# A change to a kernel

A Trainium2 kernel in raw Bass. Each change is traced through the code before it is run; then its result is given, and at the end why.

## The inputs

From the reference program:

~~~python
D_MODEL = 1024
BATCH = 1
SEQ = 256
DEPTH = 2
CHUNK = 64
N_MIXERS = 2
N_HEADS = 16
HEAD_DIM = D_MODEL // N_HEADS
IDX_HEADS = 8
IDX_DIM = 64
TOPK_MAX = 256
Q_BLOCK = 128
ATTN_SPLITS = (D_MODEL, 2 * D_MODEL, 3 * D_MODEL,
               3 * D_MODEL + IDX_HEADS * IDX_DIM,
               3 * D_MODEL + IDX_HEADS * IDX_DIM + IDX_DIM)
ATTN_PROJ = 3 * D_MODEL + IDX_HEADS * IDX_DIM + IDX_DIM + IDX_HEADS
SSM_WIDTH = D_MODEL
SSM_GROUP = 16
SSM_GROUPS = SSM_WIDTH // SSM_GROUP
SSM_STATE = 64
SSM_GROUP_BLOCK = 16
D_FF = 2816
CONV_WIDTH = 3
EPS = 1e-6
kernel_name = 'hybrid_dsa_s5_convffn_adaln'
_drawn_inputs = setup_inputs
def setup_inputs(seed: int = 0) -> dict:
    key = jax.random.key(seed)
    ks = jax.random.split(key, 24)
    f32 = jnp.float32
    n_attn = (DEPTH + 1) // 2
    n_ssm = DEPTH // 2
    G, P, GS = SSM_GROUPS, SSM_STATE, SSM_GROUP
    def nrm(k, shape, std):
        return std * jax.random.normal(k, shape, f32)
    lam_im_base = math.pi * jnp.arange(P, dtype=f32)
    return {
        'x': nrm(ks[0], (BATCH, SEQ, D_MODEL), 1.0),
        'c': nrm(ks[1], (BATCH, D_MODEL), 1.0),
        'mod_w': nrm(ks[2], (DEPTH, D_MODEL, 6 * D_MODEL), 0.5 * D_MODEL ** -0.5),
        'mod_b': nrm(ks[3], (DEPTH, 6 * D_MODEL), 0.02),
        'norm_mix_g': 1.0 + nrm(ks[4], (DEPTH, D_MODEL), 0.02),
        'norm_ffn_g': 1.0 + nrm(ks[5], (DEPTH, D_MODEL), 0.02),
        'attn_w_in': nrm(ks[6], (n_attn, D_MODEL, ATTN_PROJ), D_MODEL ** -0.5),
        'attn_w_out': nrm(ks[7], (n_attn, D_MODEL, D_MODEL), D_MODEL ** -0.5),
        'ssm_w_in': nrm(ks[8], (n_ssm, D_MODEL, SSM_WIDTH), D_MODEL ** -0.5),
        'ssm_lam_re': -0.5 + nrm(ks[9], (n_ssm, G, P), 0.01),
        'ssm_lam_im': lam_im_base + nrm(ks[10], (n_ssm, G, P), 0.01),
        'ssm_log_dt': jax.random.uniform(ks[11], (n_ssm, G), f32,
                                         minval=math.log(1e-3), maxval=math.log(1e-1)),
        'ssm_b_re': nrm(ks[12], (n_ssm, G, P, GS), (2.0 * GS) ** -0.5),
        'ssm_b_im': nrm(ks[13], (n_ssm, G, P, GS), (2.0 * GS) ** -0.5),
        'ssm_c_re': nrm(ks[14], (n_ssm, G, GS, P), 0.5),
        'ssm_c_im': nrm(ks[15], (n_ssm, G, GS, P), 0.5),
        'ssm_d': nrm(ks[16], (n_ssm, G, GS), 1.0),
        'ssm_w_glu': nrm(ks[17], (n_ssm, SSM_WIDTH, 2 * D_MODEL), SSM_WIDTH ** -0.5),
        'ffn_w_up': nrm(ks[18], (DEPTH, D_MODEL, 2 * D_FF), D_MODEL ** -0.5),
        'ffn_conv_w': nrm(ks[19], (DEPTH, CONV_WIDTH, 2 * D_FF), CONV_WIDTH ** -0.5),
        'ffn_conv_b': nrm(ks[20], (DEPTH, 2 * D_FF), 0.02),
        'ffn_w_down': nrm(ks[21], (DEPTH, D_FF, D_MODEL), D_FF ** -0.5),
        'final_g': 1.0 + nrm(ks[22], (D_MODEL,), 0.02),
    }
def setup_inputs(seed=0):
    import zlib
    import numpy as np
    out = dict(_drawn_inputs(seed))
    spreads = {}
    factors = {'norm_mix_g': 2.717,
     'norm_ffn_g': 6.643,
     'ssm_lam_re': 200.0,
     'ffn_conv_b': 7.192,
     'final_g': 24.568,
     'ssm_lam_im': 64.0,
     'ssm_log_dt': 64.0,
     'ssm_b_re': 64.0,
     'ssm_b_im': 64.0,
     'ssm_c_re': 64.0,
     'ssm_c_im': 64.0}
    for name, (base, spread) in spreads.items():
        noise = np.random.default_rng([zlib.crc32(name.encode()), seed]).standard_normal(out[name].shape)
        drawn = base * np.exp(spread * noise) if base else spread * noise
        out[name] = __import__('jax').numpy.asarray(drawn.astype(out[name].dtype))
    for name, factor in factors.items():
        out[name] = (out[name] * factor).astype(out[name].dtype)
    return out
~~~

## The kernel

This version passes the check below. Parts that the changes do not touch are left out, as marked.

~~~python
from contextlib import ExitStack
import numpy as np
import concourse.bass as bass
from concourse import mybir
from concourse.bass import ds
F32 = mybir.dt.float32
F32R = mybir.dt.float32r
ALU = mybir.AluOpType
ACT = mybir.ActivationFunctionType
AX = mybir.AxisListType
P = 128
D = 1024
KT = D // P
T = 256
HEADS, HD = 16, 64
# ... lines 16 to 21 left out
RAW, SPL = 6, 3
N_IN = 30
N_OUT = KT
# ... lines 25 to 28 left out
W_OUT = W_IN + N_IN
W_FFN0 = W_OUT + N_OUT
W_SIN = W_FFN0 + N_FFN
W_GLU = W_SIN + N_SIN
W_FFN1 = W_GLU + N_GLU
N_SLOTS = W_FFN1 + N_FFN
S_KI, S_WI, S_QI, S_Q, S_K, S_V = 0, 1, 2, 6, 14, 22
# ... lines 36 to 41 stand in the diff
TWO_PI = 6.283185307179586
ROUND = 12582912.0
C1, C2 = 6.28125, 0.0019350051879882812
# ... lines 45 to 51 left out
def build(nc, t):
    with ExitStack() as ctx:
        def sb(name, shape, dt=F32):
            return ctx.enter_context(nc.sbuf_tensor(name, shape, dt))
        def sem(name):
            return ctx.enter_context(nc.semaphore(name))
# ... lines 58 to 63 left out
        mraw = sb("mraw", [P, MS, 1024])
        gm = sb("gm", [P, 512])
        tmp8 = sb("tmp8", [P, KT * T])
# ... lines 67 to 77 left out
        modc = sb("modc", [P, 2 * 48])
        modb = sb("modb", [P, 2 * 48])
# ... lines 80 to 86 left out
        slope = sb("slope", [P, HEADS])
        epsc = sb("epsc", [P, 1])
        sides = sb("sides", [P, 2])
# ... lines 90 to 95 stand in the diff
            return a
        cur = [0]
        qkv = carve(cur, N_IN * T).rearrange("p (n t) -> p n t", n=N_IN)
# ... lines 99 to 130 left out
        kbd = mraw[:].rearrange("p a (m l n) -> p (a m) l n", m=2, l=LCH)
# ... lines 132 to 144 left out
        mslot = ([mraw[:, s, :] for s in range(MS)],
                 [tmp8[:, 0:1024], tmp8[:, 1024:2048], ffn[:, 0:1024], ffn[:, 1024:2048]])
        early = arena[:, 0:3 * MS * 1024].rearrange("p (s n) -> p s n", n=1024)
# ... lines 148 to 167 left out
        m_early = [sem(f"m_early{j}") for j in range(3 * MS)]
# ... lines 169 to 171 left out
        m_loaded = [sem(f"m_loaded{j}") for j in range(MS)]
        m_late = [sem(f"m_late{j}") for j in range(3)]
        m_odd = [sem(f"m_odd{j}") for j in range(MS)]
        hi_ready, lo_ready, slot_used = sem("hi_ready"), sem("lo_ready"), sem("slot_used")
        first_hi, first_lo, first_used = sem("first_hi"), sem("first_lo"), sem("first_used")
        ones_in = sem("ones_in")
# ... lines 178 to 183 stand in the diff
        set_up = sem("set_up")
        cond_ready = sem("cond_ready")
        prm_v, prm_a = sem("prm_v"), sem("prm_a")
# ... lines 187 to 189 left out
        act_hi, act_lo = sem("act_hi"), sem("act_lo")
# ... lines 191 to 220 left out
        def _(sp_):
            def load_w(n, i=0, free=True):
                if free:
                    sp_.wait_ge(lo_ready, n + RAW * i - RAW + 1)
                sp_.dma_start(raw[:, n % RAW, :], t["w"][n + RAW * i, :, :]).then_inc(w_loaded[n % RAW], 16)
# ... lines 226 to 232 stand in the diff
            def load_half(n, h):
                sp_.dma_start(raw_half[:, n, h, :], t["w"][n, :, 512 * h:512 * h + 512]).then_inc(
                    (w_first, w_loaded)[h][n], 16)
            def load_early(c):
                for s in range((c - 1) * MS, c * MS):
                    sp_.dma_start(early[:, s, :], t["mw"][MS + s, :, :]).then_inc(m_early[s], 16)
            for k in range(0, KT, 2):
                sp_.dma_start(x[:, k:k + 2, :], t["x"][:, k:k + 2, :]).then_inc(x_in, 16)
            load_m(0)
# ... lines 242 to 248 left out
            for dst, name in ((conv[:], "conv"), (dcol[:], "dcol"), (slope[:], "slope"), (ndist, "ndist"), (sides[:], "sides")):
                sp_.dma_start(dst, t[name]).then_inc(small_in, 16)
            load_m(4)
            with sp_.Fori(0, 4) as i:
                for n in range(RAW, 2 * RAW):
                    load_w(n, i)
            for n in range(W_OUT, W_OUT + RAW):
                load_w(n)
            def load_att(c, i=0):
                for s in range(MS):
                    sp_.wait_ge(mod_used, (c - 2 + 2 * i) * MS + s + 1)
                    sp_.dma_start(mslot[c % 2][s], t["mw"][(c + 2 * i) * MS + s, :, :]).then_inc((m_loaded, m_odd)[c % 2][s], 16)
            with sp_.Fori(0, 3) as i:
                load_att(C_ATT + 2, i)
                load_att(C_ATT + 3, i)
            load_att(C_OUT)
            for n in range(W_OUT + RAW, W_OUT + KT):
                load_w(n)
            sp_.wait_ge(pv_done, PAIRS)
            for s in range(MS):
                sp_.dma_start(late[:, s, :], t["mw"][(C_OUT + 1) * MS + s, :, :]).then_inc(m_late[0], 16)
# ... lines 270 to 282 stand in the diff
            for c in range(2):
                for s in range(MS):
                    load_w(W_GLU + RAW + 3 + MS * c + s)
                    sp_.dma_start(last[:, MS * c + s, :], t["mw"][(C_GLU + c) * MS + s, :, :]).then_inc(m_late[1 + c], 16)
            first = W_GLU + RAW + 3 + 2 * MS
            loops = (N_SLOTS - first) // RAW
            with sp_.Fori(0, loops) as i:
                for n in range(first, first + RAW):
                    load_w(n, i)
            for n in range(first + RAW * loops, N_SLOTS):
                load_w(n)
            for m in range(KT):
                sp_.wait_ge(fin_ready, m + 1)
                sp_.dma_start(t["out"][:, m, :], tmp[:, m, :]).then_inc(out_done, 16)
            sp_.wait_ge(out_done, 16 * KT)
        @block.tensor
        def _(pe):
# ... lines 300 to 304 left out
            def project(out, n, i=0, phase=None):
                pe.wait_ge(lo_ready, n + RAW * i + 1)
                for k in range(KT):
                    if phase is not None:
                        pe.wait_ge(act_lo, KT * phase + k + 1)
                    mm = three(out, n, k * P, hh[:, k, :], hl[:, k, :], k == 0, k == KT - 1)
                mm.then_inc(slot_used, 1)
# ... lines 312 to 318 stand in the diff
                        src = late[:, s, :]
                        pe.wait_ge(m_late[0], 16 * MS)
                    elif c >= C_GLU:
                        src = last[:, MS * (c - C_GLU) + s, :]
                        pe.wait_ge(m_late[1 + c - C_GLU], 16 * MS)
                    elif c >= C_FFN:
                        pe.wait_ge(m_loaded[s], 16 * (c - C_FFN // 2 + 2 * i))
                    elif c == 0:
                        pe.wait_ge(m_loaded[s], 16)
                    elif c < 4:
                        src = early[:, (c - 1) * MS + s, :]
                        pe.wait_ge(m_early[(c - 1) * MS + s], 16)
                    elif not odd:
                        pe.wait_ge(m_loaded[s], 16 * (c // 2 + i))
                    else:
                        src = mslot[1][s]
                        pe.wait_ge(m_odd[s], 16 * ((c - 3) // 2 + i))
                    for kk in range(2):
                        k = 2 * s + kk
                        j = k % 4
                        mm = pe.matmul(gv[32 * j:32 * j + 2, :], cond[:, k, 1 - odd:3 - odd],
                                       src[:, kk * 512:kk * 512 + 512], start=(k < 4 and not odd),
# ... lines 341 to 347 stand in the diff
                    if pair < 2:
                        mm = pe.matmul(misc[:, 2 * q:2 * q + 2], gm[:, q * P:(q + 1) * P], picks[:], start=True, stop=True)
                    else:
                        mm = pe.transpose(misc[:, q * P:(q + 1) * P], gm[:, q * P:(q + 1) * P], ident[:])
                mm.then_inc(cols_done, 1)
            def open_bank(bank):
                pe.matmul(bank, zrow[:, 0:P], zrow[:], start=True, stop=True, skip_group_check=True)
            def part(out, n, tiles, phase):
                pe.wait_ge(lo_ready, n + 1)
                for k in tiles:
                    pe.wait_ge(act_lo, KT * phase + k + 1)
# ... lines 359 to 361 left out
            def project_two(outs, n, phase, opened=False, tiles=range(KT)):
                pe.wait_ge(lo_ready, n + 2)
                for k in tiles:
                    pe.wait_ge(act_lo, KT * phase + k + 1)
# ... lines 366 to 372 left out
                open_bank(acc[:, 0, :])
            def open_rest():
                for b in range(1, 4):
# ... lines 376 to 382 stand in the diff
                        filler()
                    pe.wait_ge(sq_ready, KT * n + k + 1)
                    mm = pe.matmul(misc[32 * (k % 4):32 * (k % 4) + 1, T:2 * T], ones[:, 0:1], tmp[:, k, :],
# ... lines 386 to 403 left out
            def half(n, h):
                pe.wait_ge((first_lo, lo_ready)[h], n + 1)
                for kk in range(4):
                    k = 4 * h + kk
                    pe.wait_ge(act_lo, k + 1)
# ... lines 409 to 415 left out
            norm(0, 0, None)
# ... lines 417 to 422 left out
            pe.wait_ge(gm_ready, 1)
# ... lines 424 to 447 left out
            pe.wait_ge(mod_col, C_PROJ // 2)
# ... lines 449 to 468 left out
            def scores(p, a):
                pe.wait_ge(stage_ready, 6 if isinstance(p, int) and p < 2 else 3 * (p + 1))
# ... lines 471 to 481 left out
            def turn(p, a):
                pe.wait_ge(p_ready, 4 * (p + 1))
                pe.wait_ge(act_lo, KT + p)
# ... lines 485 to 488 left out
            def values(p, a):
                pe.wait_ge(tr_out, p + 1)
                pe.wait_ge(v_ready, p + 1)
                for e in range(2):
                    rows = slice(HD * e, HD * e + HD)
# ... lines 494 to 520 left out
            for p in range(5, PAIRS):
# ... lines 522 to 527 left out
                if p == PAIRS - 1:
                    part(acc[:, 1, 0:T], W_OUT + 1, range(4), 1)
# ... lines 530 to 532 left out
                if p + 2 < PAIRS:
                    gemv(C_ATT + p + 2)
            part(acc[:, 1, 0:T], W_OUT + 1, range(4, 6), 1)
# ... lines 536 to 540 left out
            norm(1, C_OUT // 2, misc[:, T:2 * T], open_rest, open_first, lambda: gemv(C_OUT))
            gemv(C_OUT + 1)
            def ffn_phase(layer, base, phase):
# ... lines 544 to 555 left out
                project_two((up[:, 0, 0:T], up[:, 0, T:2 * T]), base, phase, opened=True)
                up_step(1, base + 2)
                def two_steps(i, pair=None):
                    for h in range(2):
                        n = base + 4 + 3 * h
                        pe.wait_ge(conv_s, 4 * (FT * layer + 2 * i + h + 1))
                        up_step(h, n, i)
                        down_step(h, n + 2, i, 2 * i + h)
                        if pair is not None and h == 0:
# ... lines 565 to 577 stand in the diff
                    two_steps(0, (C_GLU // 2, 0))
                    with pe.Fori(1, 10) as i:
                        two_steps(i)
                down_step(0, base + 64, 0, 20)
                down_step(1, base + 65, 0, 21, last=True)
            ffn_phase(0, W_FFN0, 2)
            def lag_kernels(mts):
                for mt in mts:
                    for q in range(4):
                        pair = mt * 4 + q
                        for r in range(2):
                            mm = pe.matmul(up[32 * q:32 * q + 32, mt // 4, (mt % 4) * P:(mt % 4 + 1) * P],
                                           bpow[:, r, pair, LCH - 1, :], cpow[:, :, r, pair * 32:pair * 32 + 32],
# ... lines 591 to 593 left out
            lag_kernels(range(0, 5))
            norm(2, C_SIN // 2, misc[:, T:2 * T], lambda: lag_kernels(range(5, KT - 1)))
            gemv(C_SIN)
# ... lines 597 to 603 stand in the diff
                for r, bank in ((0, gv), (1, misc)):
                    for q in range(4):
                        mm = pe.transpose(bank[:, q * P:(q + 1) * P], bpow_r[:, r, (4 * mt + q) * P:(4 * mt + q + 1) * P],
# ... lines 607 to 636 left out
            def emit(mt):
# ... lines 638 to 641 left out
                for l in range(LCH):
                    for r in range(2):
                        for q in range(4):
                            pair = mt * 4 + q
# ... lines 646 to 669 left out
            for m in range(KT):
                for g in range(2):
                    if m >= 2:
                        pe.wait_ge(glu_s, m - 1)
                    if m == 0 and g == 0:
                        project_two((acc[:, 0, 0:T], acc[:, 1, 0:T]), W_GLU, 4, tiles=range(KT - 3, KT - 2))
                        part(acc[:, 2, 0:T], W_GLU + 2, range(KT - 2), 4)
                        project_two((acc[:, 0, 0:T], acc[:, 1, 0:T]), W_GLU, 4, tiles=range(KT - 2, KT))
                    elif m == 1 and g == 0:
                        part(acc[:, 2, 0:T], W_GLU + 2, range(KT - 2, KT), 4)
                        pe.wait_ge(bt_dve, KT)
                        columns(C_SIN // 2)
# ... lines 682 to 684 left out
            norm(3, C_GLU // 2, misc[:, T:2 * T], open_rest, open_first, lambda: gemv(C_GLU))
            gemv(C_GLU + 1)
            ffn_phase(1, W_FFN1, 5)
            norm(4, CH, misc[:, T:2 * T])
        @block.scalar
        def _(act):
            def split_hi(n, i=0, ring=True):
                act.wait_ge(w_loaded[n % RAW], 16 * (n // RAW + 1 + i))
                if ring:
# ... lines 694 to 702 stand in the diff
                    act.dma_start(mslot[c % 2][s], t["mw"][(c + i) * MS + s, :, :]).then_inc((m_loaded, m_odd)[c % 2][s], 16)
            def square(norm, k):
                if norm == 0:
                    if k % 2 == 0:
                        act.wait_ge(x_in, 64)
                else:
                    act.wait_ge(x_upd, KT * (norm - 1) + k + 1)
                act.activation(tmp[:, k, :], x[:, k, :], ACT.Square).then_inc(sq_ready, 1)
# ... lines 711 to 717 stand in the diff
            def fetch_root():
                act.activation(idle[:], epsc[:], ACT.Sqrt)
            def norm_hi(norm, phase, sh, row=None):
                for k in range(KT):
                    if k == KT - 2 and row is not None:
                        row_out(row)
                    act.wait_ge(hp_ready, KT * norm + k + 1)
                    act.activation(hh[:, k, :], tmp[:, k, :], ACT.Identity, bias=modc[:, sh + k:sh + k + 1]).then_inc(act_hi, 1)
# ... lines 726 to 729 left out
            act.activation(cond[:, :, 1], craw[:], ACT.Silu).then_inc(cond_ready, 1)
# ... lines 731 to 746 left out
            def first_in(k):
                act.wait_ge(hp_ready, k + 1)
                sh = 4 + k if k < 4 else 8 + k
                act.activation(hh[:, k, :], tmp[:, k, :], ACT.Identity, bias=modc[:, sh:sh + 1]).then_inc(act_hi, 1)
            act.wait_ge(csum, 1)
            row_out(0)
            first_half(0, 0)
            first_half(1, 0)
            act.wait_ge(mod_col, 1)
# ... lines 756 to 762 left out
            act.wait_ge(mod_col, 2)
# ... lines 764 to 767 left out
            for n in range(RAW):
# ... lines 769 to 773 left out
                if n == 3:
                    act.wait_ge(act_lo, KT)
                    load_m(C_PROJ + 1)
                    act.wait_ge(mod_used, MS * (C_PROJ + 1))
                    load_m(C_PROJ + 2)
            def tile_out(n, i=0):
                act.wait_ge(slot_used, n + RAW * i + 1)
                act.activation(qkv_f[:, ds((n + RAW * i) * T, T)], up[:, n % 2, 0:T], ACT.Copy).then_inc(qkv_ready, 1)
# ... lines 782 to 803 left out
            def exps(p, a):
                act.wait_ge(mx_ready, 2 * (p + 1))
                for e in range(2):
                    act.activation(sp[:, a, e, 0:T], sp[:, a, e, 0:T], ACT.Exp, bias=nmx[:, a, e:e + 1],
                                   accum_out=rs[:, a, e:e + 1]).then_inc(exp_done, 1)
                    act.activation(sp[:, a, e, T:T + P], sp[:, a, e, T:T + P], ACT.Exp,
                                   bias=nmx[:, a, 2 + e:3 + e], accum_out=rs[:, a, 2 + e:3 + e]).then_inc(exp_done, 1)
# ... lines 811 to 853 left out
            def ffn_phase(layer, base):
                def chain_a(par, s, need):
                    act.wait_ge(slot_used, need)
                    for e in range(2):
                        act.activation(cb[:, par, e, :], up[:, par, e * T:(e + 1) * T], ACT.Identity,
                                       scale=conv[:, layer, 2, ds(s + e * FT, 1)],
                                       bias=conv[:, layer, 3, ds(s + e * FT, 1)]).then_inc(tap, 1)
                def chain_b(par, s, cnt, down_used=None):
                    act.wait_ge(conv_s, 4 * (cnt + 1))
                    act.activation(sg[:, par, :], cb[:, par, 1, :], ACT.Silu).then_inc(sg_ready, 1)
                    act.wait_ge(am, cnt + 1)
                    if down_used is not None:
# ... lines 866 to 868 left out
                def step(h, s, c, i=0, extra=None):
                    chain_a(h, s, c + RAW * i)
                    if extra is not None:
                        row_out(*extra)
                    if c + 2 < N_SLOTS:
                        split_hi(c + 2, i)
                    chain_b(h, s, off + s, c + 1 + RAW * i)
                    if c + 4 < base + N_FFN:
                        split_hi(c + 3, i)
                        split_hi(c + 4, i)
                    if layer == 0 and s in pads:
                        pad(*pads[s])
                split_hi(base + 3)
                chain_a(0, 0, base + 2)
                split_hi(base + 4)
                chain_b(0, 0, off)
                split_hi(base + 5)
                chain_a(1, 1, base + 4)
                split_hi(base + 6)
                chain_b(1, 1, off + 1)
                split_hi(base + 7)
                def two_steps(i, extra=None):
                    for h in range(2):
# ... lines 892 to 902 stand in the diff
                        two_steps(i)
                for h in range(2):
                    step(h, 20 + h, base + 60 + 3 * h)
            act.wait_ge(small_in, 16 * N_SMALL)
            ffn_phase(0, W_FFN0)
            split_hi(W_SIN)
            split_hi(W_SIN + 1)
            fetch_root()
            for k in range(KT):
                square(2, k)
            root(2)
            split_hi(W_SIN + 2)
            norm_hi(2, 3, 56, C_SIN // 2)
            def lags_out():
                act.wait_ge(k_done, 1)
                act.wait_ge(kz, 1)
                for q in (1, 3):
                    rows = slice(32 * q, 32 * q + 32)
                    act.activation(kbd[rows, :, :, 32 * q:32 * q + 32],
                                   up[rows, :, :].rearrange("p b (m l n) -> p (b m) l n", m=4, l=LCH),
                                   ACT.Copy).then_inc(k_out, 1)
            def rho_out(mt):
# ... lines 925 to 927 left out
                rows = rtab[:].rearrange("p (q r j) -> p q r j", q=4, r=2)[:, :, :, 1:NJ]
                act.activation(rows, rho.unsqueeze(2).unsqueeze(3).broadcast_to([P, 4, 2, NJ - 1]),
# ... lines 930 to 989 left out
        def _(dve):
            def split_lo(n, i=0):
                dve.wait_ge(hi_ready, n + RAW * i + 1)
# ... lines 993 to 1003 stand in the diff
                dve.tensor_tensor(modc[:, ds(8 * (pair + i), 8)].rearrange("p (e q) -> p q e", e=2),
                                  misc[:, 0:8].rearrange("p (q e) -> p q e", e=2),
                                  modb[:, ds(8 * (pair + i), 8)].rearrange("p (e q) -> p q e", e=2),
                                  ALU.add).then_inc(mod_col, 1)
            def scale_columns(norm, sc):
                dve.wait_ge(mod_col, (sc + 8) // 8)
                dve.scalar_tensor_tensor(amul[:, norm, :], modc[:, sc:sc + KT], 1.0, gains[:, norm, :],
                                         ALU.add, ALU.mult).then_inc(amul_ready, 1)
            def normalise(norm):
                dve.wait_ge(rt_ready, norm + 1)
                dve.reciprocal(rt[:], rt[:]).then_inc(ri_norm, 1)
            def scaled(norm, k, spread=misc[:, T:2 * T]):
                dve.scalar_tensor_tensor(tmp[:, k, :], x[:, k, :], amul[:, norm, k:k + 1], spread,
                                         ALU.mult, ALU.mult).then_inc(hp_ready, 1)
            def low_in(k, phase, sh):
                dve.wait_ge(act_hi, KT * phase + k + 1)
                dve.scalar_tensor_tensor(hl[:, k, :], tmp[:, k, :], modc[:, sh + k:sh + k + 1],
                                         hh[:, k, :].bitcast(F32), ALU.add, ALU.subtract).then_inc(act_lo, 1)
            def norm_out(norm, phase, sh, third=None):
                dve.wait_ge(amul_ready, norm + 2)
                dve.wait_ge(rstd_ready, norm + 1)
                scaled(norm, 0)
                scaled(norm, 1)
                for k in range(KT):
                    low_in(k, phase, sh)
                    if k + 2 < KT:
                        scaled(norm, k + 2)
                    if k == 3 and third is not None:
# ... lines 1032 to 1038 left out
            def step(ins):
                ins.then_inc(prm_v, 1)
                np_[0] += 1
                dve.wait_ge(prm_v, np_[0])
# ... lines 1043 to 1099 left out
            def first_scale(h):
                dve.wait_ge(mod_col, h + 1)
                dve.scalar_tensor_tensor(amul[:, 0, 4 * h:4 * h + 4], modc[:, 8 * h:8 * h + 4], 1.0,
                                         gains[:, 0, 4 * h:4 * h + 4], ALU.add, ALU.mult).then_inc(amul_ready, 1)
            def first_low(k):
                sh = 4 + k if k < 4 else 8 + k
                dve.wait_ge(act_hi, k + 1)
                dve.scalar_tensor_tensor(hl[:, k, :], tmp[:, k, :], modc[:, sh:sh + 1],
                                         hh[:, k, :].bitcast(F32), ALU.add, ALU.subtract).then_inc(act_lo, 1)
# ... lines 1109 to 1139 left out
            for step, (qt, keys, off) in enumerate(((1, T, 0), (0, P, T))):
                dve.wait_ge(idx_relu, step + 1)
                for h in range(IH):
# ... lines 1143 to 1146 left out
                    else:
                        dve.wait_ge(idx_acc, step * 8 + h)
                        dve.scalar_tensor_tensor(out, r, wit[:, qt, h:h + 1], out, ALU.mult, ALU.add).then_inc(idx_acc, 1)
# ... lines 1150 to 1189 left out
            def masked(p, a):
                for e in range(2):
                    dve.scalar_tensor_tensor(bm[:, a, e, :], ndist, slope[:, ds(2 * p + e, 1)], msk,
                                             ALU.mult, ALU.add).then_inc(bias_ready, 1)
# ... lines 1194 to 1196 left out
                for e in range(2):
                    dve.wait_ge(bias_ready, 2 * p + e + 1)
                    dve.scalar_tensor_tensor(sp[:, a, e, :], acc[:, 2 * a + e, 0:384], HD ** -0.5, bm[:, a, e, :],
                                             ALU.mult, ALU.add).then_inc(sp_ready, 1)
# ... lines 1201 to 1216 left out
            def out_low(p):
                dve.wait_ge(act_hi, KT + p + 1)
                dve.tensor_tensor(hl_f[:, ds(p * T, T)].rearrange("p (b t) -> p b t", b=2), up[:, :, 384:512],
                                  hh_f[:, ds(p * T, T)].bitcast(F32).rearrange("p (b t) -> p b t", b=2),
                                  ALU.subtract).then_inc(act_lo, 1)
# ... lines 1222 to 1251 left out
            dve.wait_ge(mod_col, CH // 2)
            def residual(psum, k, gate):
                dve.scalar_tensor_tensor(x[:, k, :], psum, modc[:, gate + k:gate + k + 1], x[:, k, :],
                                         ALU.mult, ALU.add).then_inc(x_upd, 1)
# ... lines 1256 to 1261 left out
            norm_out(1, 2, 24, W_FFN0 + 2)
            def ffn_phase(layer, base):
                def conv_rest(par, s, cnt):
                    dve.wait_ge(tap, 2 * (cnt + 1))
                    for back in range(2):
                        for e in range(2):
                            if back:
                                dve.wait_ge(conv_s, 4 * cnt + e + 1)
                            w = conv[:, layer, 1 - back, ds(s + e * FT, 1)]
                            dve.scalar_tensor_tensor(cb[:, par, e, 1 + back:T], up[:, par, e * T:e * T + T - 1 - back], w,
                                                     cb[:, par, e, 1 + back:T], ALU.mult, ALU.add).then_inc(conv_s, 1)
                def gate(par, cnt):
                    dve.wait_ge(sg_ready, cnt + 1)
                    dve.tensor_tensor(ab[:, par, :], sg[:, par, :], cb[:, par, 0, :], ALU.mult).then_inc(am, 1)
                def low(par, cnt):
                    dve.wait_ge(a_hi, cnt + 1)
# ... lines 1278 to 1287 stand in the diff
                        col_out(*extra)
                    if c + 4 < base + N_FFN:
                        split_lo(c + 3, i)
                        split_lo(c + 4, i)
                split_lo(base + 3)
                conv_rest(0, 0, off)
                split_lo(base + 4)
                gate(0, off)
                low(0, off)
                split_lo(base + 5)
                conv_rest(1, 1, off + 1)
                split_lo(base + 6)
# ... lines 1300 to 1315 stand in the diff
                        two_steps(i)
                for h in range(2):
                    step(h, 20 + h, base + 60 + 3 * h)
# ... lines 1319 to 1321 left out
                for k in range(KT):
                    if k < KT - 2:
                        dve.wait_ge(fold_done, 3 * layer + k // 2 + 1)
                    else:
                        dve.wait_ge(slot_used, base + N_FFN)
                    residual(acc[:, k // 2, (k % 2) * T:(k % 2 + 1) * T], k, 48 * layer + 40)
            ffn_phase(0, W_FFN0)
# ... lines 1329 to 1332 left out
            def lags_out():
                dve.wait_ge(k_done, 1)
                dve.wait_ge(kz, 1)
                for q in (0, 2):
                    rows = slice(32 * q, 32 * q + 32)
                    dve.tensor_copy(kbd[rows, :, :, 32 * q:32 * q + 32],
                                    up[rows, :, :].rearrange("p b (m l n) -> p (b m) l n", m=4, l=LCH)).then_inc(k_out, 1)
            dve.wait_ge(tab_ready, 1)
            def turn_in(mt):
# ... lines 1342 to 1344 left out
                pairs = slice(4 * mt, 4 * mt + 4)
                v = acc[:, 2 + mt % 2, :].rearrange("p (q r j) -> p q r j", q=4, r=2)
                shape = [P, 4, 2, NJ]
                dve.tensor_tensor(va, v, tcos_v[:, pairs, :].unsqueeze(2).broadcast_to(shape), ALU.mult).then_inc(v_read, 1)
                dve.tensor_tensor(vb, v, tsin_v[:, pairs, :].unsqueeze(2).broadcast_to(shape), ALU.mult).then_inc(v_read, 1)
                dve.wait_ge(v_read, 2 * mt + 2)
                dve.tensor_tensor(va[:, :, 0, :], va[:, :, 0, :], vb[:, :, 1, :], ALU.add).then_inc(g_ready, 1)
# ... lines 1352 to 1356 left out
                dve.tensor_tensor_scan(g2_f, rtab[:], tmp8[:, 0:512], 0.0, ALU.mult, ALU.add).then_inc(g2_ready, 1)
            def skip(mt):
# ... lines 1359 to 1361 left out
                dve.scalar_tensor_tensor(yv[:, mt % 2, :], ffn[:, mt * T:(mt + 1) * T], dcol[:, mt:mt + 1],
                                         up[:, mt % 2, 0:T], ALU.mult, ALU.add).then_inc(yv_ready, 1)
            def low(mt):
                dve.wait_ge(act_hi, 4 * KT + mt + 1)
                dve.tensor_tensor(hl[:, mt, :], yg[:, mt, :], hh[:, mt, :].bitcast(F32),
                                  ALU.subtract).then_inc(act_lo, 1)
            def turn_last():
                dve.wait_ge(g2_ready, KT)
                pairs = slice(4 * (KT - 1), 4 * KT)
                dve.tensor_tensor(va[:, :, 0, :], g2[:, 0], tcos_v[:, pairs, :], ALU.mult).then_inc(rot_last, 1)
                dve.tensor_tensor(vb[:, :, 0, :], g2[:, 1], tsin_v[:, pairs, :], ALU.mult).then_inc(rot_last, 1)
# ... lines 1373 to 1410 left out
            for m in range(KT):
# ... lines 1412 to 1419 left out
                dve.scalar_tensor_tensor(x[:, m, :], ab[:, m % 2, :], modc[:, 64 + m:65 + m], x[:, m, :],
                                         ALU.mult, ALU.add).then_inc(x_upd, 1)
# ... lines 1422 to 1432 left out
        def _(pool):
# ... lines 1434 to 1442 left out
            with pool.Fori(1, PAIRS // 2) as i:
                for a in range(2):
                    pool.wait_ge(s_done, 2 * i + a - 1)
                    for j, s in enumerate((S_Q, S_K, S_V)):
                        pool.tensor_copy(stage[:, a, j, :], qkv_f[:, ds((s + a + 2 * i) * T, T)]).then_inc(stage_ready, 1)
            cnt = [0]
            def step(ins):
                ins.then_inc(pw, 1)
                cnt[0] += 1
                pool.wait_ge(pw, cnt[0])
# ... lines 1453 to 1459 left out
            def times(dst, src, re, im, minus_im, free=0):
                ops = (ALU.subtract, ALU.add) if not minus_im else (ALU.add, ALU.subtract)
                pace()
                step(pool.tensor_tensor(w3(t1), src[:, 0], wide(re), ALU.mult))
                pace()
                step(pool.tensor_tensor(w3(t2), src[:, 1], wide(im), ALU.mult))
# ... lines 1466 to 1470 left out
                step(pool.tensor_tensor(w3(t1), src[:, 1], wide(re), ALU.mult))
                pace()
                step(pool.tensor_tensor(w3(t2), src[:, 0], wide(im), ALU.mult))
                pace()
                step(pool.tensor_tensor(dst[:, 1], w3(t1), w3(t2), ops[1]))
            pool.wait_ge(act_lo, 16)
# ... lines 1477 to 1494 left out
            step(pool.tensor_tensor(w3(t1), turn_x[:, 0], wide("are"), ALU.mult))
            step(pool.tensor_tensor(w3(t2), turn_x[:, 1], wide("aim"), ALU.mult))
            step(pool.tensor_tensor(w3(t1), w3(t1), w3(t2), ALU.add))
# ... lines 1498 to 1504 stand in the diff
            step(pool.memset(hst[:, :, :, 0:1], 0.0))
            pool.wait_ge(tab_ready, 1)
            for mt in range(KT - 1):
                pool.wait_ge(g2_ready, mt + 1)
                pairs = slice(4 * mt, 4 * mt + 4)
                sh4 = [P, 2, 4, NJ]
                pool.tensor_tensor(rot1, g2, tcos_v[:, pairs, :].unsqueeze(1).broadcast_to(sh4), ALU.mult).then_inc(rot_s, 1)
                pool.tensor_tensor(rot2, g2, tsin_v[:, pairs, :].unsqueeze(1).broadcast_to(sh4), ALU.mult).then_inc(rot_s, 1)
# ... lines 1513 to 1517 left out
                pool.tensor_tensor(hst[:, 1, :, 1:NJ], rot1[:, 1, :, 0:NJ - 1], rot2[:, 0, :, 0:NJ - 1],
                                   ALU.add).then_inc(h_ready, 1)
                pool.wait_ge(h_ready, 2 * mt + 2)
            pool.wait_ge(g2_ready, KT)
            pairs = slice(4 * (KT - 1), 4 * KT)
            pool.tensor_tensor(rot1[:, 1], g2[:, 1], tcos_v[:, pairs, :], ALU.mult).then_inc(rot_s, 1)
            pool.tensor_tensor(rot2[:, 0], g2[:, 0], tsin_v[:, pairs, :], ALU.mult).then_inc(rot_s, 1)
            pool.wait_ge(rot_s, 2 * KT)
            pool.wait_ge(y_done, KT - 1)
            pool.tensor_tensor(hst[:, 1, :, 1:NJ], rot1[:, 1, :, 0:NJ - 1], rot2[:, 0, :, 0:NJ - 1],
                               ALU.add).then_inc(h_ready, 1)
# ... lines 1529 to 1535 left out
def _weights(a):
    k, m = a.shape
    return a.reshape(k // P, P, m // P, P).transpose(2, 1, 0, 3).reshape(m // P, P, k * P // P)
def _ffn_weights(up, down):
    u, d = _weights(up), down.reshape(FT, P, D)
# ... lines 1541 to 1544 left out
def _columns(a):
    a = a.reshape(*a.shape[:-1], a.shape[-1] // P, P)
    return np.moveaxis(a, -1, 0)
def _pairs(a):
    return a.reshape(PR, 2, 64).transpose(1, 2, 0).reshape(P, PR)
def _blocks(a):
    return a.reshape(PR, 2, 64, 16).transpose(1, 2, 0, 3).reshape(P, 512)
def layout(i):
    f = np.float32
    w_in = i["attn_w_in"][0]
    qi0 = 3 * D
    ki0 = qi0 + IH * HD
    ki, wi = w_in[:, ki0:ki0 + HD], w_in[:, ki0 + HD:]
    w_first = np.concatenate([ki, ki, wi, np.zeros((D, P - IH), f), w_in[:, qi0:ki0], w_in[:, 0:qi0]], axis=1)
    glu = _weights(i["ssm_w_glu"][0])
    glu = glu.reshape(2, KT, P, D)[::-1].transpose(1, 0, 2, 3).reshape(N_GLU, P, D)
# ... lines 1561 to 1564 left out
    mod_w = i["mod_w"].reshape(2, D, 6, D)[:, :, order].reshape(2, D, CH, 512)
    mod_b = i["mod_b"].reshape(2, 6, D)[:, order].reshape(2, CH, 512)
    first = [0, 2, 1, 3, *range(4, CH)]
# ... lines 1568 to 1573 stand in the diff
    slopes = (2.0 ** (-8.0 * np.arange(1, HEADS + 1, dtype=f) / HEADS)).astype(f)
    return {
        "w": np.stack(stream),
# ... lines 1577 to 1582 stand in the diff
        "picks": np.stack([np.arange(P) % 32 == 0, np.arange(P) % 32 == 1], axis=1).astype(f),
        "prm": np.stack([_pairs(i["ssm_lam_re"][0]), _pairs(i["ssm_lam_im"][0]),
                         _pairs(np.repeat(i["ssm_log_dt"][0][:, None], 64, axis=1))], axis=1),
        "conv": _columns(conv),
        "gains": _columns(np.stack([i["norm_mix_g"][0], i["norm_ffn_g"][0], i["norm_mix_g"][1], i["norm_ffn_g"][1],
                                    i["final_g"]])),
        "dcol": _columns(i["ssm_d"][0].reshape(D)),
        "jrow": np.repeat(np.arange(NJ, dtype=f)[None], P, axis=0),
        "slope": np.repeat(slopes[None], P, axis=0),
        "sides": np.stack([np.arange(P) < 64, np.arange(P) >= 64], axis=1).astype(f),
        "epsc": np.full((P, 1), EPS, f),
# ... lines 1594 to 1599 left out
def kernel(**inputs):
# ... lines 1601 to 1603 left out
    given = {k: np.asarray(v) for k, v in inputs.items()}
    arrays, tensors = {}, {}
    for name, a in layout(given).items():
        a = np.ascontiguousarray(a)
# ... lines 1608 to 1613 left out
    return np.ascontiguousarray(y.transpose(1, 0, 2).reshape(D, T).T).reshape(1, T, D)
~~~

## The check

Each version is built for the chip and then run in the instruction-level simulator with its race detector on. The run must end, and the outputs must be finite and agree with the reference within bounds. A version can fail by a data race, a semaphore race, a deadlock, NaN or inf, wrong values, a read of memory that it has not written, or a refusal by the build. The simulator fills memory that was never written with NaN and refuses most reads of bytes that still belong to an earlier tile.

## Change 1, to the kernel above

~~~diff
--- before.py
+++ after.py
@@ -36,6 +36,11 @@
 CH = 6 * D // 512
 MS = 4
 C_PROJ, C_ATT, C_OUT, C_FFN, C_SIN, C_GLU = 4, 6, 14, 16, 21, 22
+DOTS = 4
+def made(c):
+    return c - DOTS if isinstance(c, int) and c >= C_FFN + DOTS else c
+def rows(pair):
+    return pair - DOTS // 2 if isinstance(pair, int) and 2 * pair >= C_FFN + DOTS else pair
 LCH = 4
 NJ = T // LCH
 PR = 32
@@ -90,6 +95,7 @@
         idle = sb("idle", [P, 1])
         zrow = sb("zrow", [1, 512], mybir.dt.bfloat16)
         tmp = tmp8[:].rearrange("p (k t) -> p k t", k=KT)
+        crow = tmp8[:, 0:1024]
         def carve(cursor, n):
             a = arena[:, cursor[0]:cursor[0] + n]
             cursor[0] += n
@@ -178,6 +184,7 @@
         w_first = [sem(f"w_first{j}") for j in range(RAW)]
         mod_used = sem("mod_used")
         gm_ready = sem("gm_ready")
+        crow_in, crow_ready, dot_done = sem("crow_in"), sem("crow_ready"), sem("dot_done")
         cols_done, part_sum = sem("cols_done"), sem("part_sum")
         mod_col = sem("mod_col")
         amul_ready = sem("amul_ready")
@@ -226,7 +233,7 @@
             def load_m(c, i=0, own=None):
                 for s in range(MS):
                     if own is not None:
-                        sp_.wait_ge(mod_used, own * MS + s + 1)
+                        sp_.wait_ge(mod_used, made(own) * MS + s + 1)
                     elif not (isinstance(c, int) and isinstance(i, int) and c + i == 0):
                         sp_.wait_ge(mod_used, (c + i - 1) * MS + s + 1)
                     sp_.dma_start(mraw[:, s, :], t["mw"][(c + i) * MS + s, :, :]).then_inc(m_loaded[s], 16)
@@ -270,13 +277,17 @@
             for n in range(W_FFN0, W_FFN0 + RAW):
                 load_w(n)
             load_m(C_FFN, own=C_OUT)
+            sp_.wait_ge(act_lo, 3 * KT)
+            sp_.dma_start(crow, t["condrow"]).then_inc(crow_in, 16)
             with sp_.Fori(0, 4) as i:
                 for n in range(W_FFN0 + RAW, W_FFN0 + 3 * RAW):
                     load_w(n, 2 * i)
-                load_m(C_FFN + 1, i)
+                for s in range(MS):
+                    sp_.wait_ge(dot_done, MS * i + s + 1)
+                    sp_.dma_start(mraw[:, s, :], t["mw"][(C_FFN + 1 + i) * MS + s, :, :]).then_inc(m_loaded[s], 16)
             for n in range(W_FFN0 + 9 * RAW, W_FFN0 + 11 * RAW):
                 load_w(n)
-            load_m(C_SIN)
+            load_m(C_SIN, own=C_SIN - 1)
             for n in range(W_SIN, W_GLU + RAW + 3):
                 load_w(n)
             sp_.wait_ge(y_done, KT)
@@ -312,7 +323,7 @@
             def gemv(c, i=0, slots=range(MS)):
                 odd = c % 2
                 if c >= 2 and not odd and slots[0] == 0:
-                    pe.wait_ge(gm_ready, c // 2 + i)
+                    pe.wait_ge(gm_ready, rows(c // 2) + i)
                 for s in slots:
                     src = mraw[:, s, :]
                     if c == C_OUT + 1:
@@ -341,7 +352,7 @@
                                        stop=(k >= 4 and odd == 1), skip_group_check=True)
                     mm.then_inc(mod_used, 1)
             def columns(pair, i=0):
-                pe.wait_ge(gm_ready, pair + i + 1)
+                pe.wait_ge(gm_ready, rows(pair) + i + 1)
                 if pair:
                     pe.wait_ge(mod_col, pair + i)
                 for q in range(4):
@@ -376,7 +387,7 @@
                     open_bank(acc[:, b, :])
             def norm(n, pairs, spread, meanwhile=None, first=None, filler=None):
                 if pairs:
-                    pe.wait_ge(gm_ready, pairs)
+                    pe.wait_ge(gm_ready, rows(pairs))
                     pe.wait_ge(mod_col, pairs)
                 for k in range(KT):
                     if filler and k == KT - 1:
@@ -565,13 +576,8 @@
                             columns(*pair)
                 if layer == 0:
                     two_steps(0, (C_OUT // 2, 0))
-                    with pe.Fori(0, 2) as i:
-                        gemv(C_FFN, i)
-                        two_steps(4 * i + 1)
-                        two_steps(4 * i + 2)
-                        gemv(C_FFN + 1, i)
-                        two_steps(4 * i + 3, (C_FFN // 2, i))
-                        two_steps(4 * i + 4)
+                    with pe.Fori(1, 9) as i:
+                        two_steps(i)
                     gemv(C_SIN - 1)
                     two_steps(9)
                 else:
@@ -597,7 +603,7 @@
             lag_kernels(range(KT - 1, KT)).then_inc(k_done, 1)
             def transpose_b(mt):
                 if mt == 0:
-                    pe.wait_ge(gm_ready, C_GLU // 2)
+                    pe.wait_ge(gm_ready, rows(C_GLU // 2))
                 if mt:
                     pe.wait_ge(bt_act, mt)
                     pe.wait_ge(bt_dve, mt)
@@ -694,9 +700,9 @@
                     act.wait_ge(slot_used, n + RAW * i - SPL + 1)
                 act.activation(whi[:, n % SPL, :], raw[:, n % RAW, :], ACT.Copy).then_inc(hi_ready, 1)
             def row_out(pair, i=0):
-                act.wait_ge(mod_used, 2 * MS * (pair + i + 1))
+                act.wait_ge(mod_used, 2 * MS * (rows(pair) + i + 1))
                 if pair:
-                    act.wait_ge(cols_done, pair + i)
+                    act.wait_ge(cols_done, rows(pair) + i)
                 act.activation(gm[:], gv[:], ACT.Copy).then_inc(gm_ready, 1)
             def load_m(c, i=0):
                 for s in range(MS):
@@ -711,7 +717,7 @@
             def root(norm):
                 act.wait_ge(ssum, norm + 1)
                 if norm:
-                    act.wait_ge(cols_done, (0, C_OUT // 2, C_SIN // 2, C_GLU // 2, CH)[norm])
+                    act.wait_ge(cols_done, rows((0, C_OUT // 2, C_SIN // 2, C_GLU // 2, CH)[norm]))
                 act.activation(gm[:, 0:T], misc[:, T:2 * T], ACT.Copy).then_inc(sum_row, 1)
                 act.wait_ge(csum, norm + 1)
                 act.activation(rt[:], misc[:, 8:10], ACT.Sqrt, scale=1.0 / D, bias=epsc[:, 0:1]).then_inc(rt_ready, 1)
@@ -892,11 +898,10 @@
                         step(h, 2 * i + 2 + h, base + 6 + 3 * h, i, extra if h == 0 else None)
                 if layer == 0:
                     two_steps(0, (C_OUT // 2, 0))
-                    for i in range(2):
-                        two_steps(4 * i + 1)
-                        two_steps(4 * i + 2)
-                        two_steps(4 * i + 3, (C_FFN // 2, i))
-                        two_steps(4 * i + 4)
+                    act.wait_ge(crow_in, 16)
+                    act.activation(crow, crow, ACT.Silu).then_inc(crow_ready, 1)
+                    for i in range(1, 9):
+                        two_steps(i)
                 else:
                     two_steps(0, (C_GLU // 2, 0))
                     with act.Fori(1, 9) as i:
@@ -993,11 +998,11 @@
                 dve.tensor_tensor(wlo[:, n % SPL, :], raw[:, n % RAW, :], whi[:, n % SPL, :].bitcast(F32),
                                   ALU.subtract).then_inc(lo_ready, 1)
             def col_out(pair, i=0):
-                dve.wait_ge(cols_done, pair + i + 1)
+                dve.wait_ge(cols_done, rows(pair) + i + 1)
                 if pair >= 2:
                     parts = misc[:].rearrange("p (q j r) -> p r q j", q=4, j=4)[:, 0:2, :, :]
                     dve.tensor_reduce(gsum[:].rearrange("p (e q) -> p e q", e=2), parts, AX.X, ALU.add).then_inc(part_sum, 1)
-                    dve.wait_ge(part_sum, pair + i - 1)
+                    dve.wait_ge(part_sum, rows(pair) + i - 1)
                     dve.tensor_tensor(modc[:, ds(8 * (pair + i), 8)], gsum[:], modb[:, ds(8 * (pair + i), 8)],
                                       ALU.add).then_inc(mod_col, 1)
                     return
@@ -1278,10 +1283,22 @@
                     dve.tensor_tensor(al[:, par, :], ab[:, par, :], ah[:, par, :].bitcast(F32),
                                       ALU.subtract).then_inc(a_lo, 1)
                 off = FT * layer
-                def step(h, s, c, i=0, extra=None):
+                def dot(n, i):
+                    dve.wait_ge(m_loaded[n % MS], 16 * (C_FFN // 2 + n // MS + 2 * i))
+                    dve.wait_ge(crow_ready, 1)
+                    src = mraw[:, n % MS, :]
+                    dve.scalar_tensor_tensor(src, src, 1.0, crow, ALU.mult, ALU.mult,
+                                             accum_out=modc[:, ds(4 * C_FFN + n + 8 * i, 1)]).then_inc(dot_done, 1)
+                    if n == 7:
+                        dve.wait_ge(dot_done, 8 * (i + 1))
+                        pair = modc[:, ds(4 * C_FFN + 8 * i, 8)]
+                        dve.tensor_tensor(pair, pair, modb[:, ds(4 * C_FFN + 8 * i, 8)], ALU.add).then_inc(mod_col, 1)
+                def step(h, s, c, i=0, extra=None, product=None):
                     conv_rest(h, s, off + s)
                     if c + 2 < N_SLOTS:
                         split_lo(c + 2, i)
+                    if product is not None:
+                        dot(*product)
                     gate(h, off + s)
                     low(h, off + s)
                     if extra is not None:
@@ -1300,16 +1317,15 @@
                 gate(1, off + 1)
                 low(1, off + 1)
                 split_lo(base + 7)
-                def two_steps(i, extra=None):
+                def two_steps(i, extra=None, product=None):
                     for h in range(2):
-                        step(h, 2 * i + 2 + h, base + 6 + 3 * h, i, extra if h else None)
+                        step(h, 2 * i + 2 + h, base + 6 + 3 * h, i, extra if h else None,
+                             product and (product[0] + h, product[1]))
                 if layer == 0:
                     two_steps(0, (C_OUT // 2, 0))
                     with dve.Fori(0, 2) as i:
-                        two_steps(4 * i + 1)
-                        two_steps(4 * i + 2)
-                        two_steps(4 * i + 3, (C_FFN // 2, i))
-                        two_steps(4 * i + 4)
+                        for j in range(4):
+                            two_steps(4 * i + 1 + j, None, (2 * j, i))
                 else:
                     two_steps(0, (C_GLU // 2, 0))
                     with dve.Fori(1, 9) as i:
@@ -1498,7 +1514,7 @@
             step(pool.tensor_tensor(turn_x[:, 1], turn_x[:, 1], wide("are"), ALU.mult))
             step(pool.tensor_tensor(w3(t2), turn_x[:, 0], wide("aim"), ALU.mult))
             step(pool.tensor_tensor(w3(t2), turn_x[:, 1], w3(t2), ALU.subtract))
-            pool.wait_ge(mod_used, C_GLU * MS)
+            pool.wait_ge(mod_used, made(C_GLU) * MS)
             pool.memset(mraw[:].rearrange("p a b -> p (a b)"), 0.0).then_inc(kz, 1)
             assert cnt[0] == PW_ALL
             pool.wait_ge(padded, 2 * N_POW + 2)
@@ -1568,6 +1584,9 @@
     mod_w = np.stack([mod_w[0][:, first], mod_w[1]]).reshape(2, D, 6 * D)
     mod_b = np.stack([mod_b[0][first], mod_b[1]]).reshape(2, 6 * D)
     mw = mod_w.reshape(2, MS, 2, P, CH, 512).transpose(0, 4, 1, 3, 2, 5).reshape(2 * CH * MS, P, 1024)
+    for c in range(C_FFN, C_FFN + DOTS):
+        part = mod_w[c // CH][:, 512 * (c % CH):512 * (c % CH) + 512]
+        mw[c * MS:(c + 1) * MS] = part.T.reshape(MS, P, D)
     q = np.arange(P)[:, None]
     ndist = -np.abs(np.concatenate([q + P - np.arange(T)[None], q - np.arange(P)[None]], axis=1)).astype(f)
     conv = np.concatenate([i["ffn_conv_w"], i["ffn_conv_b"][:, None]], axis=1)
@@ -1577,6 +1596,7 @@
         "mw": mw,
         "x": i["x"][0].T.reshape(KT, P, T).transpose(1, 0, 2),
         "cond": _columns(i["c"][0]),
+        "condrow": np.repeat(i["c"][0][None], P, axis=0),
         "modb": _columns(mod_b).reshape(P, 96),
         "ident": np.eye(P, dtype=f),
         "ones": np.ones((P, P), f),
~~~

### Trace

1. Hunks in order.
- Constants: `DOTS = 4`; `made` subtracts 4 from chunk counts at or above 20, `rows` subtracts 2 from pair counts at or above 10.
- New view `crow = tmp8[:, 0:1024]`; new semaphores `crow_in`, `crow_ready`, `dot_done`.
- SP: `load_m` with `own` uses `made(own)`; `crow` is loaded after `act_lo` 24; chunks 17 to 20 load behind `dot_done`, not `mod_used`; chunk 21 loads with `own=20`.
- PE: `gm_ready` waits become `rows(...)`; `gemv` and `columns` for chunks 16 to 19 leave the FFN loop.
- ACT: `row_out` and `root` recounted; Silu of `crow` in place; rows of pairs 8 and 9 gone.
- DVE: `col_out` recounted; `dot` multiplies an `mraw` slot by `crow`, accumulates into one `modc` column, and signals `dot_done`; `step` and `two_steps` take `product`.
- Pool: `made(C_GLU) * MS` before the `mraw` memset.
- Host: chunks 16 to 19 of `mw` are transposed; `condrow` is added.

2. Do the recounted semaphores still match? Chunks 0 to 15 give `mod_used` 64, chunk 20 brings it to 68, chunk 21 to 72. `load_m(C_SIN, own=20)` waits for 65+s, which is chunk 20's slot s. `row_out(10)` waits for 8*(8+1) = 72; Pool waits for 18*4 = 72. `row_out(11)` waits for 80, after chunks 22 and 23. `gm_ready` is 8 after pair 7: `gemv(20)` wants rows(10) = 8, and `columns(10)` wants 9. `part_sum` for pair 10 wants 7, after pairs 2 to 7 gave 6. These agree.

3. Is `mod_col` still continuous? Pair 7's `col_out` gives 8. Then `if n == 7:` adds one increment per trip, so it is 9 and 10 after the loop, and `columns(10)` waits for 10. The columns are `4 * C_FFN + n + 8 * i`: 64 to 71, then 72 to 79, the same columns that pairs 8 and 9 had. Closed.

4. Host layout: for c = 16, `c // CH` = 1 and `c % CH` = 4, and `part` is [1024, 512]. `part.T.reshape(4, 128, 1024)` puts output 128s+p on partition p of slot s. Dot n uses slot n%4 and column 64+n. `condrow` holds c in natural order on every partition, so the inner products are the right ones.

5. Does `crow` collide with `tmp`? `sp_.wait_ge(act_lo, 3 * KT)` is 24, reached by the last `low_in` of norm 1, which reads `tmp`; the `hh` reads precede it through `act_hi`. The next printed writer of these bytes is `square(2, k)`, which waits for `x_upd` at least 9; the layer-0 residuals signalling that follow `dve.wait_ge(dot_done, 8 * (i + 1))` on DVE. Does the SP wait for 24 starve norm 1? W_FFN0 to W_FFN0+5 are already issued, and `norm_out(1, 2, 24, W_FFN0 + 2)` names only a slot among these. No stall there. The `pad` code is left out, so its bytes cannot be checked.

6. Operands of `dot`: `mraw`, `crow` and `modc` are fp32 in SBUF with 128 partitions, and both tensor inputs start in quadrant 0. The Trainium skill's VectorE page asks that two SBUF inputs start in the same quadrant, and they do. The wait on `m_loaded` is 16*(8 + n//4 + 2i): loads 8, 9, 10, 11 for chunks 16 to 19. The `gemv(20)` wait is 16*(20-8), load 12. Consistent.

7. Can the new SP loop make progress? It mixes weight loads with waits on DVE, on one queue. Let b = W_FFN0, RAW = 6. Trip i = 0 issues `load_w(n, 2 * i)` for n from b+6 to b+17. It then runs s = 0 to 3 with `sp_.wait_ge(dot_done, MS * i + s + 1)`: 1, 2, 3, 4. Only trip i = 1 issues b+18 to b+29. So b+18 is behind `dot_done` 4.

8. DVE for the same time. `two_steps(0, ...)` has no product; its last step has c = b+9 and splits b+12 and b+13. In the Fori trip i = 0, j = 0 is `two_steps(1, None, (0, 0))`:
- h = 0: c = b+6 with i = 1, effectively b+12. `split_lo(c + 2, i)` takes b+14, then `dot(0, 0)`, then b+15 and b+16.
- h = 1: effectively b+15. It splits b+17, runs `dot(1, 0)`, does `gate` and `low`, then splits b+18 and b+19, since c+4 is below b+66.

At that point `dot_done` is 2. Dots 2 and 3 belong to j = 1, `two_steps(2, None, (2, 0))`, later in DVE's program.

9. Does DVE need b+18 before dot 2? `split_lo` begins with `dve.wait_ge(hi_ready, n + RAW * i + 1)`; for b+12 with i = 1 this is b+19. ACT's matching `split_hi` does `act.wait_ge(w_loaded[n % RAW], 16 * (n // RAW + 1 + i))`, the count that includes the DMA of b+18 into its raw slot. That DMA is the first of SP trip i = 1. So ACT stops at `split_hi(c + 3, i)` for b+18, and DVE stops at the split of b+18 with `dot_done` at 2.

10. SP meanwhile: s = 0 passes at 1, s = 1 passes at 2, s = 2 needs 3. Count 3 needs dot 2, which is behind the split of b+18 on DVE; that needs ACT's high part, which needs the SP load behind s = 2. The cycle is SP, then DVE, then ACT, then SP.

11. Could another issuer or order break it? The SP loop contains the load of b+18, and no other engine's printed lines load that slot's turn. In the previous version the same place waited on `mod_used` for chunk 16, and `gemv(C_FFN, i)` ran on PE ahead of `two_steps(4 * i + 1)`, so all four slots were released before b+18 was needed. Here the four releases are spread over two `two_steps`, the second of which consumes weights from after the wait. No timing changes that, as every step is a wait in program order.

12. Weighing: the counts, layout, `crow` lifetime and operands hold on the printed lines. The certain fault is the wait cycle: SP holds weight b+18 behind `dot_done` 3 and 4, while DVE reaches dots 2 and 3 only after splitting b+18. The forecast is that the run stops early in layer 0's FFN, with SP, ACT and DVE waiting on each other and PE starved behind them.

Verdict before the run: it deadlocks (chance of passing: 3 in 100).

### Result

The version deadlocked.

~~~text
DeadlockException: Deadlock detected!
simulate(): machine quiescent with 7 timeline(s) still parked — deadlock:
  Core 0: ACT waits for SP, SP waits for DVE, DVE waits for ACT.
  The program has branches, so an instruction said to be still to come may never run.
  Core 0: ACT is stuck at I-5028 (EventSemaphore, just before kernel.py:701): w_loaded2 (Sem123) is 144 and must be >= 160. SP I-334 (DMACopy, kernel.py:232) adds 16 on each pass of its loop, and SP is stuck in that loop at I-8054; 9 more instructions would add to it.
  Core 0: SP is stuck at I-8054 (FusedRegOps, just before kernel.py:287): dot_done (Sem155) is 2 and must be >= 3. DVE I-6598 (TensorScalarPtr, kernel.py:1290) adds 1 on each pass of its loop, and DVE is stuck in that loop at I-6668; 7 more instructions would add to it.
  Core 0: DVE is stuck at I-6668 (TensorTensor, kernel.py:998): hi_ready (Sem138) is 56 and must be >= 57. ACT I-5029 (Activation, kernel.py:701) would add 1, but comes 1 instruction after I-5028, where ACT is stuck; 95 more instructions would add to it.
  Core 0: PL is stuck at I-7834 (TensorTensor, kernel.py:1485): padded (Sem198) is 0 and must be >= 2. ACT I-5034 (Activation, kernel.py:851) would add 1, but comes 4 instructions after I-5028, where ACT is stuck; 17 more instructions would add to it.
  Core 0: PE is stuck at I-2232 (EventSemaphore, just before kernel.py:313): lo_ready (Sem139) is 56 and must be >= 57. DVE I-6581 (TensorTensor, kernel.py:998) adds 1 on each pass of its loop, and DVE is stuck in that loop at I-6668; 75 more instructions would add to it.
~~~

## Trying a fix

Steps 9 and 10 found this cycle. ACT's `w_loaded2` 160 and DVE's `hi_ready` 57 are for weight W_FFN0+18, and SP stops at `dot_done` 3. A repair must put W_FFN0+18 to W_FFN0+23 before the waits, in every trip.

~~~diff
--- before.py
+++ after.py
@@ -280,11 +280,13 @@
             sp_.wait_ge(act_lo, 3 * KT)
             sp_.dma_start(crow, t["condrow"]).then_inc(crow_in, 16)
+            for n in range(W_FFN0 + RAW, W_FFN0 + 2 * RAW):
+                load_w(n)
             with sp_.Fori(0, 4) as i:
-                for n in range(W_FFN0 + RAW, W_FFN0 + 3 * RAW):
+                for n in range(W_FFN0 + 2 * RAW, W_FFN0 + 4 * RAW):
                     load_w(n, 2 * i)
                 for s in range(MS):
                     sp_.wait_ge(dot_done, MS * i + s + 1)
                     sp_.dma_start(mraw[:, s, :], t["mw"][(C_FFN + 1 + i) * MS + s, :, :]).then_inc(m_loaded[s], 16)
-            for n in range(W_FFN0 + 9 * RAW, W_FFN0 + 11 * RAW):
+            for n in range(W_FFN0 + 10 * RAW, W_FFN0 + 11 * RAW):
                 load_w(n)
             load_m(C_SIN, own=C_SIN - 1)
~~~

Trip i now loads through W_FFN0+12i+23, the last split before dot 4i+3. The next chunk is issued before SP needs the split of W_FFN0+12i+27, which follows dot 4i+4; no cycle remains in either direction. The loads still cover W_FFN0+6 to W_FFN0+65 once, in order. The main risk is a hidden fault: left-out code may use the bytes of `crow`, and the accumulated dots have not been checked for values. Chance of passing: 73 in 100.

The patched version passed the check.

The run confirms, in the simulator only (the patched version was not run on a chip), that the wait cycle is gone and the outputs agree. It cures the fault and keeps the whole change, but slot 0's refill now also waits for the split of W_FFN0+17. The cause's "must put W_FFN0+18 to W_FFN0+23 before the waits" is too strict: +18 to +20 are needed before the third wait, +21 to +23 before the fourth.

## Why change 1 failed

The deciding rule comes from the code and the message: a queue stops at an unmet wait, so loads behind it never issue. The weight loop also stood in the passing kernel, where `gemv(C_FFN, i)` released all four slots ahead of `two_steps(4 * i + 1)`. A chip should hang too (not run): the Trainium skill's page on hangs names unsatisfiable semaphore waits.

The trace in hindsight. The forecast was right, and steps 7 to 10 decided it. The `pad` bytes in step 5 rested on left-out code. The deadlock itself settles neither the recounted semaphores nor the host layout nor the `crow` lifetime. The patched version keeps all of those lines and passes, which supports them in the simulator only; no run tested any one of those hunks alone.

To carry over. When a slot release moves from one engine's early burst to steps spread through another engine's weight loop, check for each release which weights the releasing engine consumes first. Where the queue that holds the release wait also issues those loads, they must stand ahead of that wait; otherwise a queue that does not depend on that release must issue them.
